# A change to a kernel

A Trainium2 kernel in raw Bass. Each change is traced through the code before it is run; then its result is given, and at the end why.

## The inputs

From the reference program:

~~~python
D_MODEL = 1024
BATCH = 1
SEQ = 1024
DEPTH = 1
CHUNK = 64
S5_WIDTH = 512
S5_GROUP = 16
S5_GROUPS = S5_WIDTH // S5_GROUP
S5_STATE = 64
CONV_WIDTH = 512
CONV_K = 3
ATTN_HEADS = 8
HEAD_DIM = 64
ATTN_WIDTH = ATTN_HEADS * HEAD_DIM
Q_BLOCK = 128
N_BRANCH = 3
MIX_WIDTH = S5_WIDTH + CONV_WIDTH + ATTN_WIDTH
D_FF = 4 * D_MODEL
IN_WIDTH = S5_WIDTH + 3 * CONV_WIDTH + 3 * ATTN_WIDTH + ATTN_HEADS + N_BRANCH * D_MODEL
EPS = 1e-6
NEG_INF = -1e30
N_HEADS = 4
MIX_W = N_HEADS * HEAD_DIM
N_BRANCH_2 = 4
ATT_LEFT_CHUNKS = 8
ATT_BAND = (ATT_LEFT_CHUNKS + 1) * CHUNK
REL_MAX = 256
REL_SIZE = REL_MAX + CHUNK
NEG_BIG = -1e30
HG_BLOCK = 16
LOG_FLOOR = 1e-30
GM_BLOCK = 128
GM_GROUPS = N_HEADS
GM_GROUP_W = MIX_W // GM_GROUPS
CONV_W = 4
LRU_C = 8.0
FFN_HIDDEN = ((8 * D_MODEL // 3 + 255) // 256) * 256
IN_SIZES = [MIX_W] * 11 + [N_BRANCH_2 * D_MODEL]
IN_COLS = sum(IN_SIZES)
_first_inputs = second_inputs
_narrow_inputs = second_inputs
def setup_inputs(seed=0):
    out = dict(first_inputs(seed))
    for name, value in second_inputs(seed + 1).items():
        if name != "x":
            out[name + "_2"] = value
    return out
def setup_inputs(seed=0):
    import zlib
    import numpy as np
    out = dict(_drawn_inputs(seed))
    spreads = {}
    factors = {'b_gate': 8.0,
     's5_a_re': 8.0,
     's5_b_re': 3.307,
     's5_b_im': 3.329,
     's5_c_re': 3.293,
     's5_c_im': 3.295}
    for name, (base, spread) in spreads.items():
        noise = np.random.default_rng([zlib.crc32(name.encode()), seed]).standard_normal(out[name].shape)
        drawn = base * np.exp(spread * noise) if base else spread * noise
        out[name] = __import__('jax').numpy.asarray(drawn.astype(out[name].dtype))
    for name, factor in factors.items():
        out[name] = (out[name] * factor).astype(out[name].dtype)
    return out
~~~

## The kernel

This version passes the check below. Parts that the changes do not touch are left out, as marked.

~~~python
import math
from contextlib import ExitStack, contextmanager
import numpy as np
import concourse.bass as bass
from concourse import mybir
from concourse.alu_op_type import AluOpType as ALU
P = 128
L = 1024
D = 1024
KT = D // P
HALF = 512
HD = 64
# ... lines 13 to 15 left out
T = 8
CH = L // T
FOX_HEADS = 8
FF1 = 4096
# ... lines 20 to 22 left out
HID2 = 2816
# ... lines 24 to 35 left out
VEC_NAMES = (("g_pre_mix", 8), ("g_post_mix", 8), ("g_pre_mlp", 8), ("g_post_mlp", 8), ("b_gate", 24),
             ("conv_w", 12), ("a_re", 16), ("a_im", 16), ("log_dt", 16),
             ("norm_mix_pre", 8), ("norm_mix_post", 8), ("norm_ffn_pre", 8), ("norm_ffn_post", 8),
# ... lines 39 to 46 left out
class Lane:
    def __init__(self, engine, sem, start):
        self.engine, self.sem = engine, sem
# ... lines 50 to 54 left out
    def after(self, *marks):
        for m in marks:
            if m is not None:
                self.engine.wait_ge(m[0], m[1])
        return self.engine
    def then(self, *marks):
        return self.after((self.sem, self.n), *marks)
    def mark(self, instruction):
        instruction.then_inc(self.sem, self.unit)
        self.n = self.n + self.unit
        self.here += self.unit
        return (self.sem, self.n)
    def last(self):
        return (self.sem, self.n)
    def turn_ago(self, mark):
        return (self.sem, mark[1] - self.per)
class Count(Lane):
    def __init__(self, sem, unit=16):
        self.sem, self.unit = sem, unit
        COUNTERS.append(self)
        self.n = self.here = self.per = 0
@contextmanager
def loop(nc, turns, per):
    start = {c: c.n for c in per}
    fixed = {c: c.n for c in COUNTERS if c not in per}
    with nc.Fori(0, turns) as i:
# ... lines 81 to 84 left out
        assert all(c.n is fixed[c] for c in fixed), [c.sem.name for c in fixed if c.n is not fixed[c]]
# ... lines 86 to 91 left out
def _build(nc, ctx, t, out):
# ... lines 93 to 101 left out
    def sem(name):
        return ctx.enter_context(nc.semaphore(name))
    def scratch(name, shape):
        return nc.dram_tensor(name, shape, F32, kind="Internal").ap()
    proj1, proj2 = scratch("proj1", (N1, P, L)), scratch("proj2", (N2, P, L))
    mixed1 = scratch("mixed1", (12, P, L))
# ... lines 108 to 113 stand in the diff
    s5_u = scratch("s5_u", (4 * P, T, CH))
    V = Lane(nc.vector, sem("vector"), 1024)
    A = Lane(nc.scalar, sem("scalar"), 1024)
    G = Lane(nc.gpsimd, sem("gpsimd"), 1024)
    PE = Lane(nc.tensor, sem("tensor"), 1024)
    load = Count(sem("load"))
    store = Count(sem("store"))
    loads = [Count(sem(f"load{n}")) for n in range(2)]
    stores = [Count(sem(f"store{n}")) for n in range(2)]
    outs = [Count(sem(f"out{n}")) for n in range(2)]
    x_in_sem = [Count(sem(f"x_in{n}")) for n in range(KT)]
    u_in = [Count(sem(f"u_in{n}")) for n in range(4)]
    s5_in = Count(sem("s5_in"))
    dl_in = Count(sem("dl_in"))
    lru_in = Count(sem("lru_in"))
    hg_in = [Count(sem(f"hg_in{n}")) for n in range(2)]
    glu_in = [Count(sem(f"glu_in{n}")) for n in range(2)]
    qk_in = Count(sem("qk_in"))
    v_in = Count(sem("v_in"))
# ... lines 133 to 139 stand in the diff
    class Woven:
        def __init__(self, tiles, n_tiles, points):
            self.tiles, self.n_tiles, self.points = tiles, n_tiles, points
# ... lines 143 to 189 left out
    bank = [ctx.enter_context(nc.psum_tensor(f"bank{i}", [P, HALF], F32)) for i in (6, 7)]
    act_hi = sb(ctx, "act_hi", [P, KT, L], F32R)
    act_lo = sb(ctx, "act_lo", [P, KT, L], F32R)
# ... lines 193 to 198 left out
    G.mark(G.then().affine_select(out=ident[:], in_=ident[:], compare_op=ALU.not_equal, fill=1.0, base=0,
                                  pattern=[[-1, P]], channel_multiplier=1))
    G.mark(G.then().memset(causal[:], 0.0))
    G.mark(G.then().affine_select(out=causal[:], in_=causal[:], compare_op=ALU.is_ge, fill=-1e30, base=0,
                                  pattern=[[-1, P]], channel_multiplier=1))
# ... lines 204 to 211 left out
    def split_unit(b, slot, fills, pieces=1):
        nc.scalar.wait_ge(s_raw[slot], 16 * fills)
        nc.scalar.wait_ge(s_mm, b + 1)
        nc.scalar.copy(whi[:, slot, :], raw[:, slot, :]).then_inc(s_whi, 1)
# ... lines 216 to 230 left out
    def products(i, base, per_turn, n_out, tiles, rhs, evict, ahead=False, own=None):
        packed = n_out * tiles == 8 * per_turn
        for o in range(n_out):
            at = (used["blocks"] + o) % 2
            reads, out_pair = pair_read[at], pair[at]
            for k in range(tiles):
# ... lines 237 to 239 left out
                if w == 0:
                    if not ahead and (own is None or n // 8 + 1 < own):
                        split_unit(b + 1, 1 - slot, i * (per_turn // 2) + ((base + n // 8 + 1) // 2 + 1))
                    if own is None or n // 8 + 1 < own:
# ... lines 244 to 249 left out
                for n_pass, (wt, a) in enumerate(((w_hi, hi), (w_hi, lo), (w_lo, hi))):
                    for h in range(2):
                        last = nc.tensor.matmul(out_pair[:, h * HALF:(h + 1) * HALF], wt, a[:, h * HALF:(h + 1) * HALF],
# ... lines 253 to 280 left out
    pair_read = [Count(sem(f"pair_read{n}"), 1) for n in range(2)]
# ... lines 282 to 301 left out
    def spread_inv_sqrt(rstd, scale, mark, g=1, rows=False, between=None):
        t_ = tok[:, 0:L // P * g]
        if rows:
# ... lines 305 to 307 left out
            V.mark(V.then().reduce_sum(t_, r3, AX.X))
            V.mark(V.then().tensor_scalar(t_, t_, scale, EPS, ALU.mult, ALU.add))
        else:
            V.mark(V.after(mark).tensor_scalar(t_, wide[:, 0:L // P * g], scale, EPS, ALU.mult, ALU.add))
        a = A.mark(A.after(V.last()).activation(t_, t_, ACT.Sqrt))
        v = V.mark(V.after(a).reciprocal(t_, t_))
        if between:
            between()
        for h in range(2):
# ... lines 317 to 322 left out
            spread = A.mark(A.after(PE.mark(last)).copy(rstd[:, h * HALF:(h + 1) * HALF],
                                                        wide[:, h * HALF:(h + 1) * HALF]))
        return spread
    class TwoBlocks:
# ... lines 327 to 332 left out
        def tile(self, o, h, k):
            b = self.base + o
            slot, half = b % 2, slice(h * HALF, (h + 1) * HALF)
# ... lines 336 to 365 left out
        def evicted(self, o, h, evict):
            at = self.pairs[o]
            evict(o, slice(h * HALF, (h + 1) * HALF), pair[at][:, h * HALF:(h + 1) * HALF], self.ready[o, h],
# ... lines 369 to 375 left out
    def half_root(n, ps, scale, mark, rows=None):
        tk = tok[:, 4 * n:4 * n + 4]
        if rows is not None:
# ... lines 379 to 393 left out
    def bridge(tail, tail_evict, y, squares, x, x_ready, sq, gain, out_dram, next_gain, head=None, head_evict=None,
               last_square=None):
        halves = [slice(h * HALF, (h + 1) * HALF) for h in range(2)]
# ... lines 397 to 413 left out
        added, split, done = {}, {}, {0: [], 1: []}
        lag = (2, KT)
        def add(h, k):
            yk, half = y[:, k, halves[h]], halves[h]
# ... lines 418 to 424 stand in the diff
                SP.wait_ge(*added[h, k])
                stores[k % 2].mark(SP.dma_start(out_dram[k][:, half], yk))
                return
            V.mark(V.after(y_scale[h]).tensor_tensor(yk, yk, bank[h][:], ALU.mult))
            added[h, k] = V.mark(V.then(x_ready[k]).scalar_tensor_tensor(yk, yk, col(gain, k), x(k)[:, half],
                                                                        ALU.mult, ALU.add))
            if h:
                SP.wait_ge(*added[1, k])
                stores[k % 2].mark(SP.dma_start(out_dram[k], y[:, k, :]))
        def step(h, k):
# ... lines 435 to 437 left out
            if not next_gain:
                return
            g = col(next_gain, k)
            a = A.mark(A.after(added[h, k]).activation(act_hi[:, k, half], yk, ACT.Copy, scale=g))
            split[h, k] = V.mark(V.after(a).scalar_tensor_tensor(act_lo[:, k, half], yk, g,
                                                                 act_hi[:, k, half].bitcast(F32),
# ... lines 444 to 453 left out
        for k in range(KT):
            step(0, k)
            if k == (1 if next_gain else 0):
                if next_gain:
# ... lines 458 to 460 left out
            if k == 2:
                half_sums(bank[1][:], squares[:, halves[1]], True, False, summed)
                sums = half_sums(bank[1][:], last_square[0], False, True, last_square[1])
            if k == 3:
                root = half_root(1, bank[1][:], 1.0 / D, sums)
            if k == 5:
                y_scale[1] = half_spread(1, bank[1][:], root)
        if next_gain:
# ... lines 469 to 471 left out
        for k in range(KT):
            step(1, k)
            if next_gain and k == 0:
                root = half_root(2, sides[0], 1.0 / D, done[0][-1], rs[:, halves[0]])
            if next_gain and k == 2:
                spread = half_spread(2, sides[0], root)
            if next_gain and k == 3:
                rs_ready = A.mark(A.after(spread).copy(rs[:, halves[0]], sides[0]))
        if next_gain:
            V.after(rs_ready)
            head.evicted(0, 0, head_evict)
# ... lines 483 to 489 left out
            V.after(A.mark(A.after(spread).copy(rs[:, halves[1]], sides[1])))
            for o, h in ((0, 1), (1, 0), (1, 1)):
                head.evicted(o, h, head_evict)
# ... lines 493 to 516 left out
    def transposes(dst, src, n, width, src_mark, rows=P, free=None, between=None, after=None):
        done = free
        for j0 in range(0, n, 4):
# ... lines 520 to 523 left out
            for j in range(m):
                dst_j = bank[0][:, j * width:(j + 1) * width]
                if rows == P:
                    last = nc.tensor.transpose(dst_j, src(j0 + j), ident[:])
                else:
                    last = nc.tensor.matmul(dst_j, src(j0 + j), ident[0:rows, 0:rows], start=True, stop=True)
            ready = PE.mark(last)
            done = A.mark(A.after(ready).copy(dst[:, j0:j0 + m, :], bank[0][:, 0:m * width]
# ... lines 532 to 570 left out
    def attention(heads, tiles, src, rows, stored, mixed, row0, head_bias, add_bias, name, beside, first_queue=nc.sync):
# ... lines 572 to 728 left out
        loaded, diagonal, read, parts = {}, {}, {}, []
# ... lines 730 to 764 left out
    def s5(first_two, first_evicts, w, stored):
        RE, IM = 0, 1
        with ExitStack() as keep:
# ... lines 768 to 856 left out
            early = small()
            got = None
            with ExitStack() as at:
# ... lines 860 to 873 left out
                for k in range(KT):
# ... lines 875 to 884 left out
                    if k == KT - 1:
                        sums = [half_sums(bank[h][:], squares[:, halves[h]], True, True, added[k]) for h in range(2)]
# ... lines 887 to 1109 left out
            gated = {}
# ... lines 1111 to 1193 left out
    def hgrn(constants, stored):
# ... lines 1195 to 1197 left out
        with ExitStack() as at:
# ... lines 1199 to 1370 left out
            sigmoids, gated = silus(0)
            logs_done = decays(0, logs(0, sigmoids, gated))
            point(8)
            for i in range(2):
# ... lines 1375 to 1380 left out
                if i == 0:
                    sigmoids, gated = silus(1)
# ... lines 1383 to 1401 left out
    def gmlp(at, ops, x):
# ... lines 1403 to 1423 left out
        for k in range(2):
            a = A.mark(A.then().activation(sq[:, k, :], v[:, k, :], ACT.Square))
            sums = row_sums(sq[:, k, :], k, 2, a)
# ... lines 1427 to 1459 left out
        for mark in freed:
# ... lines 1461 to 1472 left out
        convolved, read = [], None
# ... lines 1474 to 1517 left out
    class Operands:
        def __init__(self, at, n_in, name):
            self.hi, self.lo = (sb(at, name + n, [P, n_in, L], F32R) for n in "hl")
# ... lines 1521 to 1526 left out
        def split_turned(self, n, at):
            src = self.hi[:, at, :].bitcast(F32).rearrange("p (j m) -> p m j", j=T)
# ... lines 1529 to 1531 left out
        def split(self, first, end):
            for n in range(first, end):
                hi, lo = self.hi[:, n, :], self.lo[:, n, :]
                a = A.mark(A.after(self.arrived[n]).copy(hi, lo.bitcast(F32)))
                self.ready[n] = V.mark(V.after(a).tensor_tensor(lo, lo.bitcast(F32), hi.bitcast(F32), ALU.subtract))
        def split_of(self, n, src, mark):
            a = A.mark(A.after(mark).copy(self.hi[:, n, :], src))
            self.ready[n] = V.mark(V.after(a).tensor_tensor(self.lo[:, n, :], src, self.hi[:, n, :].bitcast(F32),
                                                            ALU.subtract))
    def merge(ops, proj, gate_row, branches, gate_bias, gates, sums, parts, stored, rows_stored, late_splits):
        tiles = 12 // branches if branches == 3 else 2
        n_out = KT * branches
        fetched, opened, high = {}, {}, {}
# ... lines 1545 to 1549 left out
        def open_gate(o):
            g, br = gates[o % branches], o % branches
            bias = col(gate_bias, 8 * br + o // branches) if gate_bias else 0.0
            opened[o] = A.mark(A.after(fetched[o]).activation(g, g, ACT.Sigmoid, bias=bias))
# ... lines 1554 to 1558 left out
        def evict(i, o, psum, ready, read):
            block, br = o // branches, o % branches
            part, g, m = parts[br % 2], gates[br], sums[block % len(sums)]
            if o == (2 if branches == 4 else 0):
                V.after(*rows_stored())
            if br == 0:
                done = read(V.then(ready, opened[o]).tensor_tensor(m, g, psum[:], ALU.mult))
            else:
                free = (G.sem, G.n - (branches == 4 and br > 1))
                done = read(V.then(ready, opened[o], free).tensor_tensor(part, g, psum[:], ALU.mult))
# ... lines 1569 to 1576 left out
            if br == branches - 1:
                high[block] = A.mark(A.after(V.last()).copy(act_hi[:, block, :], m))
            later = len(sums) > 1
            if br == (0 if later else branches - 1) and block >= later or o == n_out - 1 and later:
                b = block - (later and br == 0)
                V.mark(V.after(high[b]).tensor_tensor(act_lo[:, b, :], sums[b % len(sums)], act_hi[:, b, :].bitcast(F32),
# ... lines 1583 to 1592 left out
    mixed_in = [Count(sem(f"mixed_in{n}")) for n in range(12)]
    gate_in = [Count(sem(f"gate_in{n}")) for n in range(4)]
    class Late:
        def __init__(self, at, name):
            self.sq, self.sq_r = twins(at, name + "q", [P, L])
            self.squares, self.squares_r = twins(at, name + "ss", [P, L])
            self.hh, self.hl = sb(at, name + "hh", [P, 8, L], F32R), sb(at, name + "hl", [P, 8, L], F32R)
            self.x, self.x_r = twins(at, name + "v", [P, 2, L])
            self.y, self.y_r = twins(at, name + "y", [P, KT, L])
        def square_row(self, h, n):
            return (self.x[:, 0, 0:HALF], self.x[:, 0, HALF:L], self.sq[:, 0:HALF])[h + n]
    def mix_out(late, x_dram, gain, out_dram, next_gain, head_evict):
        y, sq, squares = late.y, late.sq, late.squares
# ... lines 1606 to 1608 left out
        x_ready = [x_in_sem[k].mark(SP.dma_start(late.hl[:, k, :].bitcast(F32), x_dram[k])) for k in range(KT)]
# ... lines 1610 to 1616 left out
        def tail_evict(o, half, psum, ready, read):
            dst = y[:, 6 + o, half]
            a = read(A.after(ready).copy(dst, psum))
# ... lines 1620 to 1625 left out
        bridge(TwoBlocks(KT, act_rhs, split=True), tail_evict, y, squares, lambda k: late.hl[:, k, :].bitcast(F32), x_ready,
               late.square_row, gain, out_dram, next_gain, TwoBlocks(KT, act_rhs, called=True), head_evict, last_square)
    def hidden_out(late, hidden, o, index, mark):
        SP.wait_ge(*mark)
        return hid_out[o].mark(SP.dma_start(hidden[index], late.x[:, o, :]))
    def first_hidden(late, hidden, gated):
        x = late.x
        def relu2(o, half, psum, ready, read):
            v = read(V.after(ready).scalar_tensor_tensor(x[:, o, half], psum, 0.0, rs[:, half], ALU.max, ALU.mult))
            a = A.mark(A.after(v).activation(x[:, o, half], x[:, o, half], ACT.Square))
            if half.start:
                hidden_out(late, hidden, o, o, a)
        def swiglu(o, half, psum, ready, read):
            v = read(V.after(ready).tensor_tensor(x[:, o, half], psum, rs[:, half], ALU.mult))
            if o == 0:
                A.mark(A.after(v).activation(x[:, 0, half], x[:, 0, half], ACT.Silu))
            else:
                v = V.mark(V.after(v, A.last()).tensor_tensor(x[:, 1, half], x[:, 0, half], x[:, 1, half], ALU.mult))
# ... lines 1644 to 1650 stand in the diff
        pairs = pairs_in_all - 2
        base = used["units"]
        V.after(*(s.last() for s in stores))
        A.after(*(s.last() for s in stores))
        stored = {}
        def evict_relu2(i, o, psum, ready, read):
# ... lines 1657 to 1659 left out
            hidden_out(late, hidden, o, 2 + o, a)
        def evict_swiglu(i, o, psum, ready, read):
# ... lines 1662 to 1664 left out
            else:
                v = V.mark(V.after(v, A.last()).tensor_tensor(x[:, 1, :], x[:, 0, :], x[:, 1, :], ALU.mult))
                hidden_out(late, hidden, 1, 1, v)
        T2, T1, T4, T3 = range(4)
        roles = ((0, H0), (T3,), (T2,), (1, H0), (T1,), (T4,), (1, H1), (0, H1))
        def operand(of, r, k):
            if len(r) == 1:
                return of[:, 2 * r[0] + k // 2, k % 2 * HALF:(k % 2 + 1) * HALF]
            return of[:, 4 * r[0] + k, r[1]]
        def two_tiles(of, r, j, n):
            if len(r) == 1:
                return of[:, 2 * r[0] + j, 0:n * HALF].rearrange("p (m c) -> p m c", c=HALF)
            return of[:, 4 * r[0] + 2 * j:4 * r[0] + 2 * j + n, r[1]]
        def side(of, r):
            return (act_hi, act_lo)[of] if len(r) == 2 else (hh, hl)[of]
        t_src = {T1: lambda k: y[:, k, H1], T2: lambda k: y[:, k, H0],
                 T3: lambda k: y[:, k + 4, H1], T4: lambda k: y[:, k + 4, H0]}
        scaled_at, summed_at, b_ready = {}, {}, {}
        def scale_row(k):
            scaled_at[k] = A.mark(A.after(V.last()).activation(y[:, k, :], y[:, k, :], ACT.Copy, scale=col(act_gain, k)))
        def differences(k):
            y0, y1 = y[:, k, :], y[:, k + 4, :]
            summed_at[T3, k] = V.mark(V.after(scaled_at[k]).scalar_tensor_tensor(
                y1[:, H1], y1[:, H1], col(act_gain, k + 4), y0[:, H1], ALU.mult, ALU.subtract))
            summed_at[T1, k] = V.mark(nc.vector.tensor_tensor(y0[:, H1], y0[:, H1], y0[:, H0], ALU.subtract))
            summed_at[T2, k] = V.mark(V.then().tensor_tensor(y0[:, H0], y0[:, H0], y1[:, H1], ALU.add))
        def fourth(k):
            y0, y1 = y[:, k, :], y[:, k + 4, :]
            summed_at[T4, k] = V.mark(V.after(summed_at[T2, k]).scalar_tensor_tensor(
                y1[:, H0], y1[:, H0], col(act_gain, k + 4), y0[:, H0], ALU.mult, ALU.subtract))
        def t_high(i, k):
            return A.mark(A.after(summed_at[i, k]).copy(operand(hh, (i,), k), t_src[i](k)))
        def t_low(i, k, high):
            b_ready[i, k] = V.mark(V.after(high).tensor_tensor(operand(hl, (i,), k), t_src[i](k),
                                                               operand(hh, (i,), k).bitcast(F32), ALU.subtract))
        first = base + 2
        n_groups = len(groups)
        total = pairs + 4 * n_groups - 1
        last = total - 1
        first_m = [sum(groups[:g]) // 2 for g in range(n_groups)]
        a, b, c, d = (pair[at][:, half] for at in range(2) for half in (H0, H1))
        w_free, sums_of, high_of, weights, done = {}, {}, {}, {}, {}
        def group_of(q):
            return (q - pairs) // 4
        def tiles_of(q):
            return 4 if q < pairs else groups[group_of(q)] // 2
        def ring(q, p):
            w = tiles_of(q) * P
            if p > 2:
                slot, at = (first + (p > 4)) % 2, (p - 3) % 2 * HALF
                return whi[:, slot, at:at + w], wlo[:, slot, at:at + w]
            if q == 0 and p == 2:
                return late.y_r[:, 4, H1], late.y_r[:, 5, H1]
            if q == 0:
                row = (late.sq_r, late.squares_r)[p]
            elif q < pairs:
                row = late.y_r[:, (0, 1, 5)[p], :]
            elif p < 2:
                row = late.x_r[:, p, :]
            else:
                row = late.y_r[:, 5, :] if q == pairs else rs_r
            return row[:, 0:w], row[:, HALF:HALF + w]
        sum_at = {4: wide[:, H0], 2: wide[:, H1], 1: bank[0][:], 6: bank[1][:]}
        def place_free(q, p):
# ... lines 1729 to 1731 left out
                if p == 2:
                    return [b_ready[T3, 0], b_ready[T3, 1]]
                return [(s_mm, first + (1 if p < 5 else 2))]
# ... lines 1735 to 1741 stand in the diff
        def quarters(q):
            u, w = first + 2 * q, tiles_of(q) * P
            r0, r1 = raw[:, u % 2, :], raw[:, (u + 1) % 2, :]
# ... lines 1745 to 1749 left out
        def w_sum(q, p):
            a11, a12, a21, a22 = quarters(q)
            w = tiles_of(q) * P
            to, s1, s2 = (sum_at[n][:, 0:w] for n in (p, 4, 2))
            if p == 1:
                raw_here(nc.vector, q)
                m = V.then(*(() if q else bridge_done)).tensor_tensor(to, a11, a21, ALU.subtract)
            elif p == 4:
                m = V.then().tensor_tensor(to, a21, a22, ALU.add)
            elif p == 2:
                m = V.then().tensor_tensor(to, s1, a11, ALU.subtract)
            else:
                m = V.then(high_of[q, 2]).tensor_tensor(to, a12, s2, ALU.subtract)
            sums_of[q, p] = V.mark(m)
        def w_high(q, p):
# ... lines 1765 to 1768 left out
            src = {0: a11, 3: a12, 5: a22}[p] if p in (0, 3, 5) else sum_at[p][:, 0:tiles_of(q) * P]
            high_of[q, p] = A.mark(nc.scalar.copy(ring(q, p)[0], src))
# ... lines 1771 to 1809 left out
        second = products(0, base, 2, 2, KT, act_rhs, evict_swiglu if gated else evict_relu2, own=2)
# ... lines 1811 to 1813 left out
        high = {}
        for k in range(4):
            differences(k)
            high[T3, k] = t_high(T3, k)
        bridge_done = [PE.last(), G.last(), A.last()]
        for k in range(4):
            t_low(T3, k, high[T3, k])
# ... lines 1821 to 1828 left out
        for k in range(4):
            high[T2, k] = t_high(T2, k)
# ... lines 1831 to 1836 left out
        for k in range(4):
            high[T1, k] = t_high(T1, k)
# ... lines 1839 to 1841 left out
        for k in range(4):
            t_low(T2, k, high[T2, k])
        w_high(0, 4)
        w_low(0, 4)
        for k in range(4):
            t_low(T1, k, high[T1, k])
# ... lines 1848 to 1854 left out
        def fourth_sums():
            for k in range(4):
                fourth(k)
                high[T4, k] = t_high(T4, k)
                if k:
                    t_low(T4, k - 1, high[T4, k - 1])
                if k == 2:
                    w_high(1, 0)
                    w_low(1, 0)
            t_low(T4, 3, high[T4, 3])
            w_low(0, 6)
# ... lines 1866 to 1872 stand in the diff
            PE.after(weights[q, p])
            if p == 0:
                PE.after(a_read[q - 1] if q else entered[0])
# ... lines 1876 to 1885 left out
            r = roles[p]
            n = tiles_of(q)
            for k in range(n):
                if q == 0 and len(r) == 1:
# ... lines 1890 to 1895 stand in the diff
                    mm = nc.tensor.matmul(at, wt, act, start=k == 0 and n_pass == 0 and p < 2,
                                          stop=k == n - 1 and n_pass == 2, skip_group_check=True)
            if p in (4, 6):
# ... lines 1899 to 1902 left out
        def seeds(q, p):
            if p == 0:
                a_to_b[q] = A.mark(A.after(done[q, 0], b_read[q - 1] if q else entered[2]).copy(b, a))
            elif p == 2:
                b_to_c[q] = A.mark(A.after(done[q, 2], c_read[q - 1] if q else entered[1]).copy(c, b))
        def scaled_into(to, psum, part):
            if gated:
                return V.mark(nc.vector.tensor_tensor(to, psum, rs[:, part], ALU.mult))
            return V.mark(nc.vector.scalar_tensor_tensor(to, psum, 0.0, rs[:, part], ALU.max, ALU.mult))
        def out_row(q, o, n, row, mark):
            SP.wait_ge(*mark)
            stored[n] = row_store(q, o).mark(SP.dma_start(hidden[n], row))
        def rows_of(q):
            if gated:
                return y[:, 4, :] if q % 2 else sq[:], y[:, 2 + q % 2, :]
            return (sq[:], y[:, 4, :]) if q % 2 else (y[:, 2, :], y[:, 3, :])
        def row_store(q, o):
            return hid_out[q % 2 if gated else 2 * (q % 2) + o]
# ... lines 1921 to 1923 left out
        def inner(q, p):
            x0, x1 = rows_of(q)
            if p == 1:
                d_mid[q] = A.mark(A.after(done[q, 1], c_mid.get(q - 1), d_read.get(q - 1)).copy(t7, d))
            elif p == 2:
                b_read[q] = A.mark(nc.scalar.copy(tu, b))
            elif p == 3:
                V.after(done[q, 3], None if gated else row_store(q, 0).last())
                a_read[q] = scaled_into(x0[:, H0], a, H0)
            elif p == 4:
                V.after(done[q, 4], d_mid[q], row_store(q, 1).last())
                c_mid[q] = V.mark(nc.vector.tensor_tensor(x1[:, H1], t7, c, ALU.add))
            elif p == 5:
                V.after(done[q, 5], b_read[q], row_store(q, 1).last())
                d_read[q] = V.mark(nc.vector.tensor_tensor(x1[:, H0], tu, d, ALU.add))
            elif p == 6:
                V.after(done[q, 6])
                c_read[q] = scaled_into(x0[:, H1], c, H1)
                rs_read[0] = c_read[q]
                later[q, 0] = A.mark(A.after(c_read[q]).activation(x0, x0, ACT.Silu if gated else ACT.Square))
            if p == later_of_4_5(q):
                V.then()
                m = scaled_into(x1, x1, slice(0, L))
                if not gated:
                    later[q, 1] = A.mark(A.after(m).activation(x1, x1, ACT.Square))
# ... lines 1949 to 1951 left out
        def finish(q):
            x0, x1 = rows_of(q)
            if not gated:
                V.after(later[q, 0])
                half_sums_of(q + 2, x0, x1)
                return
            m = V.mark(V.after(later[q, 0]).tensor_tensor(x1, x0, x1, ALU.mult))
            out_row(q, 1, q + 2, x1, m)
            if q % 2:
# ... lines 1961 to 1989 stand in the diff
            def into(dst, psum, n, fresh):
                V.after(done[q, n])
                if fresh and g == 0:
                    return V.mark(nc.vector.tensor_copy(dst, psum))
                return V.mark(V.then().tensor_tensor(dst, dst, psum, ALU.add))
            if p == 1:
                if g == 0 and i == 1:
                    V.after(*(s.last() for s in hid_out))
                if g == 0 and i == 3:
                    V.after(hid_sum.last())
                d_mid[q] = into(r1[:, H1], d, 1, True)
            elif p == 2:
                V.after(b_to_c[q])
                b_read[q] = into(r1[:, H0], b, 2, True)
            elif p == 3:
                a_read[q] = into(r0[:, H0], a, 3, True)
            elif p == 4:
                c_mid[q] = into(r1[:, H1], c, 4, False)
            elif p == 5:
                d_read[q] = into(r1[:, H0], d, 5, False)
            elif p == 6:
                c_read[q] = into(r0[:, H1], c, 6, True)
                if g == n_groups - 1:
                    squared(r0, c_read[q])
            if p == later_of_4_5(q) and g == n_groups - 1:
                squared(r1, V.last())
        squared_at = []
        def squared(row, mark):
# ... lines 2018 to 2024 stand in the diff
            if len(r) == 1:
                SP.wait_ge(*sum_stored[m + count - 1])
                src = sums[m:m + count, :, r[0] // 2, r[0] % 2 * HALF:(r[0] % 2 + 1) * HALF]
            else:
                for t_ in range(2 * m + r[0], 2 * (m + count) + r[0], 2):
                    SP.wait_ge(*(stored[t_] if t_ in stored else first_stored[1 if gated else t_ % 2]))
                src = hidden.rearrange("(m s) p l -> m s p l", s=2)[m:m + count, r[0], :, r[1]]
            return src.rearrange("m p c -> p m c")
# ... lines 2033 to 2038 stand in the diff
                here[g, n, j] = hid_in[j][n].mark(SP.dma_start(to, src))
        def load_early(g, n):
            for j in range(2):
                SP.wait_ge(*(role_ready[g - 1, n, j] if g else done[0, 0]))
                to = two_tiles(waiting[n], roles[7], j, min(2, groups[g] // 2 - 2 * j)).bitcast(F32)
                src = role_source(g, n, j)
                here[g, n, j] = hid_in[j][n].mark(SP.dma_start(to, src))
        def split_role(g, n, mark=None):
            r, kt = roles[n], groups[g] // 2
            for j in range(2):
                count = min(2, kt - 2 * j)
                hi, lo = (two_tiles(side(of, r), r, j, count) for of in range(2))
                src = (two_tiles(waiting[n], roles[7], j, count) if n in waiting else lo).bitcast(F32)
                m = A.mark(A.after(here[g, n, j], mark).copy(hi, src))
                role_ready[g, n, j] = V.mark(V.after(m).tensor_tensor(lo, src, hi.bitcast(F32), ALU.subtract))
        x_ready = {}
        after = used["units"] + 2 * total
        next_group = {pairs - 1 + 4 * g: g for g in range(n_groups)}
        def period(q):
            first_two, third = [(q, 0), (q, 1)], [(q - 1, 6)] if q else []
# ... lines 2059 to 2065 stand in the diff
                product(n, p)
                seeds(n, p)
                if n in next_group and p not in waiting:
                    load_role(next_group[n], p, done[n, p])
                if (n, p) == (last, 6):
                    split_unit(after + 1, 1 - after % 2, (after + 1) // 2 + 1)
                (inner if n < pairs else outer)(n, p)
                if q == 0 and p == 2:
# ... lines 2074 to 2097 stand in the diff
                    else:
                        split_role(opened_last, 7)
                if q == pairs and p == 2:
# ... lines 2101 to 2106 left out
                elif n == last:
                    if len(roles[p]) == 1:
                        SP.wait_ge(*done[last, p])
                        for k in (2 * roles[p][0], 2 * roles[p][0] + 1):
                            x_ready[k] = x_in_sem[k].mark(SP.dma_start(hl[:, k, :].bitcast(F32), x_dram[k]))
                    if p == 4:
                        split_unit(after, after % 2, after // 2 + 1)
# ... lines 2114 to 2121 stand in the diff
        V.after(done[last, 6])
        kt = groups[-1] // 2
        def tail_rhs(o, k):
            row = k if k < kt else 4 + k - kt
            if o == 0:
                for n in ((0, 7) if k < kt else (3, 6)):
                    PE.after(role_ready[n_groups - 1, n, (row % 4) // 2])
            return act_hi[:, row, :], act_lo[:, row, :]
# ... lines 2130 to 2137 left out
        tail = TwoBlocks(2 * kt, tail_rhs, split=True, final=not next_gain)
        bridge(tail, tail_evict, y, squares, lambda k: hl[:, k, :].bitcast(F32), x_ready,
               late.square_row, gain, out_dram, next_gain,
               TwoBlocks(KT, act_rhs, called=True) if next_gain else None, head_evict, last_square)
# ... lines 2142 to 2211 left out
        advance(n, n)
        next(merging)
    with ExitStack() as at:
# ... lines 2215 to 2221 stand in the diff
        buf = sb(at, "p2", [P, 2, L])
        stored = {row: outs[row - AQ].last() for row in (AQ, AQ + 1)}
        rows = [AK, AV, AK + 1, AV + 1, *range(BQ, N2)]
# ... lines 2225 to 2227 left out
        with Woven(products(0, used["units"], 52, 52, KT, act_rhs, evict), 52 * KT, 1) as w:
            with ExitStack() as early:
                hgrn_const, constants_beside = hgrn_constants(early)
# ... lines 2231 to 2241 left out
            next(merging)
        advance(52, 52)
        next(merging)
# ... lines 2245 to 2251 stand in the diff
def _tiles(w):
    k, n = w.shape
    return w.reshape(k // P, P, n // P, P).transpose(2, 0, 1, 3)
# ... lines 2255 to 2259 left out
def _stream(x):
# ... lines 2261 to 2275 left out
    n = HID2 // P
# ... lines 2277 to 2283 left out
def _lay_out(x):
# ... lines 2285 to 2287 left out
    v = {
        "g_pre_mix": cols(x["g_pre_mix"]), "g_post_mix": cols(x["g_post_mix"]), "g_pre_mlp": cols(x["g_pre_mlp"]),
        "g_post_mlp": cols(x["g_post_mlp"]), "b_gate": cols(x["b_gate"]), "conv_w": cols(x["conv_w"]),
        "a_re": pairs(x["s5_a_re"]), "a_im": pairs(x["s5_a_im"]),
        "log_dt": np.repeat(x["s5_log_dt"].reshape(PAIRS, 2).T, S5_P, axis=0),
        "norm_mix_pre": cols(x["norm_mix_pre_2"]), "norm_mix_post": cols(x["norm_mix_post_2"]),
        "norm_ffn_pre": cols(x["norm_ffn_pre_2"]), "norm_ffn_post": cols(x["norm_ffn_post_2"]),
# ... lines 2295 to 2336 left out
~~~

## The check

Each version is built for the chip and then run in the instruction-level simulator with its race detector on. The run must end, and the outputs must be finite and agree with the reference within bounds. A version can fail by a data race, a semaphore race, a deadlock, NaN or inf, wrong values, a read of memory that it has not written, or a refusal by the build. The simulator fills memory that was never written with NaN and refuses most reads of bytes that still belong to an earlier tile. The race detector takes semaphore waits and drains, with what follows from them, as order. Queue order serves between TensorE's matmuls and transposes, except in the row-tile case below; on another engine it does not order a compute instruction's write after an earlier compute instruction's read, whatever the distance. It also counts as data races, when nothing orders them, two engines on one PSUM bank and 32-partition quadrant, reads included; two matmuls from different row tiles of one tiling mode into one bank and quadrant; and two Pool instructions in which different Q7 cores both read or both write the same 16 partitions, the cores being counted from each operand's start partition. A wait on an engine's compute instruction covers its earlier compute instructions. Most reads of SBUF or PSUM bytes last written under another tensor's name are refused, padding included.

## Change 1, to the kernel above

~~~diff
--- before.py
+++ after.py
@@ -108,6 +108,7 @@
     mixed2 = scratch("mixed2", (8, P, L))
     x0, x1, x2, x3 = (scratch(n, (KT, P, L)) for n in ("x0", "x1", "x2", "x3"))
     hidden1, hidden2 = scratch("hidden1", (FF1 // P, P, L)), scratch("hidden2", (HID2 // P, P, L))
+    splits1, splits2 = scratch("splits1", (FF1 // P // 2, P, 2, L)), scratch("splits2", (HID2 // P // 2, P, 2, L))
     sums1, sums2 = scratch("sums1", (FF1 // P // 2, P, 2, L)), scratch("sums2", (HID2 // P // 2, P, 2, L))
     fox_cum = scratch("fox_cum", (FOX_HEADS, L))
     fox_log = scratch("fox_log", (P, L * FOX_HEADS // P))
@@ -133,7 +134,7 @@
     x0_out = Count(sem("x0_out"))
     bias_load = [Count(sem(f"bias{n}")) for n in range(2)]
     hid_out = [Count(sem(f"hid_out{n}")) for n in range(4)]
-    hid_sum = Count(sem("hid_sum"))
+    hid_sum, hid_split = Count(sem("hid_sum")), Count(sem("hid_split"))
     hid_in = [[Count(sem(f"hid_in{m}{n}")) for n in range(KT)] for m in range(2)]
     SP = nc.sync
     background = []
@@ -418,7 +419,7 @@
             if not next_gain:
                 scaled = V.mark(V.after(y_scale[h], x_ready[k]).scalar_tensor_tensor(yk, yk, col(gain, k), bank[h][:],
                                                                                      ALU.mult, ALU.mult))
-                if k in (0, 2, 4, 6):
+                if k % 4 < 3:
                     added[h, k] = G.mark(G.after(scaled, x_ready[k]).tensor_tensor(yk, yk, x(k)[:, half], ALU.add))
                 else:
                     added[h, k] = V.mark(V.then().tensor_tensor(yk, yk, x(k)[:, half], ALU.add))
@@ -1644,7 +1645,7 @@
                 if half.start:
                     hidden_out(late, hidden, 1, 0, v)
         return swiglu if gated else relu2
-    def mlp(late, x_dram, gain, out_dram, next_gain, act_gain, hidden, sums, groups, gated, head_evict=None):
+    def mlp(late, x_dram, gain, out_dram, next_gain, act_gain, hidden, sums, splits, groups, gated, head_evict=None):
         sq, squares, hh, hl, x, y = late.sq, late.squares, late.hh, late.hl, late.x, late.y
         H0, H1 = slice(0, HALF), slice(HALF, L)
         pairs_in_all = sum(groups) if gated else sum(groups) // 2
@@ -1735,7 +1736,7 @@
             if q == 1 and p < 3:
                 return [b_ready[T2, 1], b_ready[T1, 1], b_ready[T4, 1], done[0, 2] if p == 2 else None]
             if q == pairs and p < 2:
-                return [x_read[0], done[q - 1, p]]
+                return [hid_split.last(), done[q - 1, p]]
             if q == pairs + 1 and p == 2:
                 return [rs_read[0], done[q - 1, 2]]
             return [done[q - 1, p]]
@@ -1866,7 +1867,7 @@
         entered = {0: pair_read[0].last(), 1: pair_read[1].last(), 2: pair_read[0].last()}
         a_to_b, b_to_c, a_read, c_mid, c_read, d_mid, d_read, b_read = ({} for _ in range(8))
         t7, tu = squares[:, H0], squares[:, H1]
-        x_read, rs_read = [None], [None]
+        sum_split, rs_read, x_r = [None], [None], late.x_r
         def product(q, p):
             at = (a, d, b, a, c, d, c)[p]
             hi, lo = ring(q, p)
@@ -1890,6 +1891,8 @@
                     PE.after(b_ready[r[0], k])
                 if q >= pairs and (q - pairs) % 4 == 0 and k % 2 == 0:
                     PE.after(role_ready[group_of(q), p, k // 2])
+                    if p in (4, 5) and split_ahead(group_of(q)):
+                        PE.after(role_ready[group_of(q), p, 1])
                 w_hi, w_lo = (w[:, k * P:(k + 1) * P] for w in (hi, lo))
                 b_hi, b_lo = operand(side(0, r), r, k), operand(side(1, r), r, k)
                 for n_pass, (wt, act) in enumerate(((w_hi, b_hi), (w_hi, b_lo), (w_lo, b_hi))):
@@ -1961,29 +1964,38 @@
                 V.then()
                 half_sums_of((q + 2) // 2, y[:, 2, :], x1)
         sum_stored = {}
+        split_stored = {}
+        def split_ahead(g):
+            return g < n_groups - 1
         def half_sums_of(m, even, odd):
             def to(i):
                 return y[:, 6 + i // 2, i % 2 * HALF:(i % 2 + 1) * HALF]
-            V.after(hid_sum.last())
+            V.after(hid_sum.last(), sum_split[0])
             V.mark(nc.vector.tensor_tensor(to(T3), odd[:, H1], even[:, H1], ALU.subtract))
             V.mark(nc.vector.tensor_tensor(to(T1), even[:, H1], even[:, H0], ALU.subtract))
             V.mark(V.then().tensor_tensor(to(T2), even[:, H0], to(T3), ALU.add))
             v = V.mark(V.then().tensor_tensor(to(T4), odd[:, H0], to(T2), ALU.subtract))
             SP.wait_ge(*v)
             sum_stored[m] = hid_sum.mark(SP.dma_start(sums[m], y[:, 6:8, :]))
-            return v
+            if m >= first_m[-1]:
+                return
+            src = y[:, 6:8, :].rearrange("p s c -> p (s c)")[:, HALF:3 * HALF]
+            high = A.mark(A.after(hid_split.last(), v, *first_stored).copy(x_r[:, 0, :], src))
+            low = V.mark(V.after(high).tensor_tensor(x_r[:, 1, :], src, x_r[:, 0, :].bitcast(F32), ALU.subtract))
+            sum_split[0] = low
+            SP.wait_ge(*low)
+            split_stored[m] = hid_split.mark(SP.dma_start(splits[m], x_r[:].bitcast(F32)))
         early = [0] if gated else [0, 1]
         first_stored = [s.last() for s in hid_out]
         early_in = {}
         def early_load(m):
             for s in first_stored:
                 SP.wait_ge(*s)
-            if x_read[0]:
-                SP.wait_ge(*x_read[0])
+            SP.wait_ge(*hid_split.last())
             early_in[m] = [hid_in[n][0].mark(SP.dma_start(x[:, n, :], hidden[2 * m + n])) for n in range(2)]
         def early_sums(m):
             V.after(*early_in[m])
-            x_read[0] = half_sums_of(m, x[:, 0, :], x[:, 1, :])
+            half_sums_of(m, x[:, 0, :], x[:, 1, :])
         def outer(q, p):
             g, i = group_of(q), (q - pairs) % 4
             r0, r1 = y[:, 2 * i, :], y[:, 2 * i + 1, :]
@@ -2018,7 +2030,7 @@
             m = A.mark(A.after(mark, *squared_at[-1:]).activation(sq[:], row, ACT.Square))
             squared_at.append(G.mark(G.after(m).tensor_tensor(squares[:], squares[:], sq[:], ALU.add)))
         here, role_ready = {}, {}
-        waiting = {4: act_hi, 5: act_lo}
+        waiting = {0: act_hi, 1: act_lo}
         def role_source(g, n, j):
             r, kt = roles[n], groups[g] // 2
             m, count = first_m[g] + 2 * j, min(2, kt - 2 * j)
@@ -2033,6 +2045,14 @@
         def load_role(g, n, *marks):
             for m in marks:
                 SP.wait_ge(*m)
+            if n in (4, 5) and split_ahead(g):
+                m, t_ = first_m[g], roles[n][0]
+                SP.wait_ge(*split_stored[m + 3])
+                for j, half in ((0, hh), (1, hl)):
+                    to = half[:, 2 * t_:2 * t_ + 2, :].rearrange("p s (m c) -> p (s m) c", c=HALF).bitcast(F32)
+                    src = splits[m:m + 4, :, j, (H0, H1)[n - 4]].rearrange("m p c -> p m c")
+                    role_ready[g, n, j] = hid_in[j][n].mark(SP.dma_start(to, src))
+                return
             for j in range(2):
                 to = two_tiles(side(1, roles[n]), roles[n], j, min(2, groups[g] // 2 - 2 * j)).bitcast(F32)
                 src = role_source(g, n, j)
@@ -2059,7 +2079,7 @@
             if q == last:
                 return [*first_two, *third, (q, 2), (q, 3), (q, 4), (q, 5), (q, 6)]
             return [*first_two, *third, (q, 2), (q, 3), *((q, p) for p in ((5, 4) if q else (4, 5)))]
-        split_late = {(0, 0): 2, (0, 1): 3, (-1, 6): 5, (0, 2): 4, (0, 5): 6}
+        split_late = {0: 2, 1: 3, 6: 5, 2: 4, 5: 6}
         for q in range(total):
             changing, opened, opened_last = (next_group.get(n) for n in (q, q - 1, q - 2))
             for n, p in period(q):
@@ -2074,24 +2094,24 @@
                     fourth_sums()
                 if q and p == 0:
                     w_low(q, 4)
-                    if q % 2 == 0 and q // 2 <= len(early):
-                        early_sums(early[q // 2 - 1])
                 if q and p == 6 and n < last:
                     w_high(q, 6)
                 if q and p == 2:
                     w_low(q, 6)
+                    if 2 <= q < 2 + len(early):
+                        early_sums(early[q - 2])
                     if q <= pairs and not gated:
                         rows_out(q - 1)
-                if changing is not None and p in (3, 5):
-                    split_role(changing, 0 if p == 3 else 1)
-                if opened is not None and (n - q, p) in split_late:
-                    split_role(opened, split_late[n - q, p], done[q - 1, 5])
+                if changing is not None and p in (1, 2):
+                    split_role(changing, p - 1, done[q, p - 1])
+                if opened is not None and p in split_late and not (p in (6, 2) and split_ahead(opened)):
+                    split_role(opened, split_late[p])
                 if 0 < q < pairs - 1 and p == 3:
                     finish(q - 1)
                 if p == 4 and 0 <= q - (pairs - (1 if gated else 0)) < 2:
                     finish(q - (1 if gated else 2))
                 if q + 2 in next_group and p in (0, 1):
-                    load_early(next_group[q + 2], 4 + p)
+                    load_early(next_group[q + 2], p)
                 if opened_last == n_groups - 1 and p in (0, 5):
                     if p == 0:
                         load_role(opened_last, 7, *(role_ready[opened_last, r, j] for r in waiting for j in range(2)))
@@ -2114,8 +2134,8 @@
                         fetch_unit(after + 2, after % 2)
             if q < last:
                 w_fetch(q + 1)
-            if q % 2 == 0 and q // 2 < len(early):
-                early_load(early[q // 2])
+            if 1 <= q < 1 + len(early):
+                early_load(early[q - 1])
         advance(2 * total, 2 * total)
         PE.after(a_read[last], b_read[last], c_read[last], d_read[last])
         A.after(done[last, 6])
@@ -2215,7 +2235,7 @@
         late = Late(at, "f1")
         SP.wait_ge(*x0_out.last())
         mix_out(late, x0, "g_post_mix", x1, "g_pre_mlp", first_hidden(late, hidden1, False))
-        mlp(late, x1, "g_post_mlp", x2, "norm_mix_pre", "g_pre_mlp", hidden1, sums1, (8, 8, 8, 8), False,
+        mlp(late, x1, "g_post_mlp", x2, "norm_mix_pre", "g_pre_mlp", hidden1, sums1, splits1, (8, 8, 8, 8), False,
             first_rows(proj2, AQ, late.x))
         barrier()
     with ExitStack() as at:
@@ -2245,7 +2265,7 @@
     with ExitStack() as at:
         late = Late(at, "f2")
         mix_out(late, x2, "norm_mix_post", x3, "norm_ffn_pre", first_hidden(late, hidden2, True))
-        mlp(late, x3, "norm_ffn_post", out, None, "norm_ffn_pre", hidden2, sums2, (8, 8, 6), True)
+        mlp(late, x3, "norm_ffn_post", out, None, "norm_ffn_pre", hidden2, sums2, splits2, (8, 8, 6), True)
     for s, n in ((0, (used["units"] + 2) // 2), (1, (used["units"] + 1) // 2)):
         SP.wait_ge(s_raw[s], 16 * n)
     barrier()
~~~

### Trace

**1. The hunks, in order.**
- a. New DRAM `splits1` (16,P,2,L) and `splits2` (11,P,2,L).
- b. New semaphore `hid_split`.
- c. `bridge.add`: GpSimd adds for k = 0,1,2,4,5,6 instead of 0,2,4,6.
- d. `mlp` takes `splits`.
- e. `place_free(pairs, p<2)` waits on `hid_split.last()` instead of `x_read[0]`.
- f. `x_read` gives way to `sum_split` and `x_r`.
- g. `product`: extra PE wait on `role_ready[g,p,1]` for p = 4,5.
- h. `half_sums_of` splits the middle of `y[:,6:8]` into `x_r[:,0]` and `x_r[:,1]`, then stores to `splits[m]`. `early_load` waits on `hid_split`.
- i. `waiting` holds roles 0,1 instead of 4,5.
- j. `load_role` loads roles 4,5 from `splits` into `hh` and `hl` on `hid_in[j][n]`.
- k. `split_late` is keyed by p only and loses the mark `done[q-1,5]`.
- l. `early_sums` and `early_load` move. `split_role(changing, p-1, done[q,p-1])` runs at p = 1,2.
- m. Call sites.

**2. Numbers.** First MLP: `pairs_in_all` = 16, `pairs` = 14, `total` = 29, `next_group` = {13,17,21,25}, `first_m` = [0,4,8,12]. Gated MLP: `pairs` = 20, `next_group` = {19,23,27}, `first_m` = [0,4,8].

**3. Layout of the split.** `to(i)` puts T2,T1 in `y[:,6]` and T4,T3 in `y[:,7]`. Flat columns `HALF:3*HALF` are therefore T1 then T4, 1024 wide, matching `x_r[:,0,:]`. `roles[4]` = (T1,) takes H0 and `roles[5]` = (T4,) takes H1. The destination `(s m) c` puts tile k at row 2t + k//2, column half k%2, which is what `operand` reads. Every split-ahead group has 4 tiles. The indices agree.

**4. Do the dictionary keys exist when looked up?** `split_stored[m]` exists for m < 12, or m < 8 when gated. `finish(q)` makes m = q+2.
- Group 0 needs key 3 at n = 13, made in period 2.
- Group 2 needs key 11 at n = 21, made in period 10.
- Gated: m = 3 comes from q = 5 and m = 7 from q = 13, both before period 19.

Every lookup resolves, so the build raises nothing here.

**5. The staging in `x`.**
- The ACT copy waits on `hid_split.last()`, `v` and `first_stored`. That covers the previous store, the readers of `x` in the early case (`v` is the last of them), and the first hidden stores.
- `low` waits on `high`, and SP waits on `low`.
- The next `half_sums_of` waits on `sum_split[0]` before it rewrites `y[:,6:8]`.

Order in the first MLP:
- End of period 1: `early_load(0)`. `hid_split.last()` is 0 there, a trivial wait.
- `finish(0)` in period 1 (p = 3, q = 1) runs earlier than that and makes m = 2. So the count is already 16 and the wait is real, which corrects the line above.
- Period 2: `early_sums(0)` at p = 2, then `finish(1)` at p = 3. Its copy waits on the m = 0 store.
- End of period 2: `early_load(1)` waits on count 48.
- Period 3: `early_sums(1)` at p = 2 comes before `finish(2)`.

No split lands between an early load and its use. `x` and `x_r` come from `twins`, whose lines are left out.

**6. `hid_split` as a semaphore.** Each store follows `low`, `low` follows `high`, and `high` waited on the full previous count. One DMA is in flight at a time, so each wait value has one meaning.

**7. `hid_in[j][0]`.** `early_load` and `load_early(g,0)` now share it. The first `load_early` runs at q = 11 after `done[0,0]` only. In period 3 VectorE waited on `early_in`, and SP later waits on `v`, which follows that. The earlier increment is therefore ordered. For later groups `role_ready[g-1,n,j]` covers the previous load.

**8. Early staging of roles 0,1.**
- At q = 11 the sources for group 0 are hidden tiles 0..7, and SP waits on `stored` or `first_stored`.
- The target is the role 7 place, (0,H1) of `act_hi` or `act_lo`. Products p = 0..6 never read role 7.
- For g = 1 the load is at q = 15, and `role_ready[0,n,j]` was set in period 13.
- `split_role(changing,0,done[q,0])` writes role 0's place after its last reader. For p = 2, `done[q,1]` frees T3.
- Role 7 of the last group loads after roles 0 and 1 are split.

These close.

**9. Re-keyed `split_late`.** In an opened period q the order is (q,0), (q,1), (q−1,6), (q,2), (q,3), (q,5), (q,4). The keys hit the same five positions as before.
- Role 6 is loaded at (q−1,6) and split at p = 5.
- For split-ahead groups, roles 5 and 4 are skipped.
- For the last group they load into `lo` after `done[n,p]` at n = 25 and split from there.

The dropped mark `done[q-1,5]` is replaced by `here`, because the load follows `done[n,p]` of that role's last reader. Roles 2 and 3 are covered the same way.

**10. Loads from `splits`.**
- `load_role(g,4,done[n,4])` overwrites both `hh` and `hl` after the last PE reader.
- PE waits on j = 0 (k = 0) and j = 1 through the new line.
- `hid_in[j][4]` is used once per group. The next use follows `done`, which follows those PE waits.
- `split_stored[m+3]` covers all four tiles only if it is the latest store. Emission order is 2,0,3,1,4…, so the counts are m2 = 16, m0 = 32, m3 = 48, m1 = 64. For group 0, SP waits for 48, which does not include m = 1.
- SP itself, however, later executes `SP.wait_ge(*low)` for m = 4, and that `high` waited on count 64. This happens in period 3, long before period 13.
- Gated: m = 1 comes from `finish(1)` in period 2 at p = 3, after m = 0, so the order is ascending.

The gap closes through that chain.

**11. Who frees `y[:,6:8]` for `outer`?** At i = 3, g = 0, `outer` waits on `hid_sum` on VectorE. The new readers are `high` and `low`.
- The last `low` is m = 11.
- The later `half_sums_of(12)` waits on `sum_split[0]` on VectorE.
- Gated: m = 8 follows in the same way.

This is ordered.

**12. Ring use of `x_r` at q = pairs.** `place_free` waits on the last split store. The old `x_read[0]` is implied, since every store follows the early `v`. No split follows, because later m ≥ `first_m[-1]`. How `place_free` is consumed (`w_high`, `w_low`) is in lines left out.

**13. GpSimd adds in `bridge`.**
- Adds for k = 0,1,2 now follow one another on Pool.
- All operands are SBUF and start at partition 0, so each Q7 core keeps its own 16 partitions.
- The rows `yk` are disjoint, and each add waits on `scaled`.
- Stores use `stores[k % 2]`. With the wait `added[h,k]` before each store, the semaphore use is unchanged in count. The final waits on it are left out.

**14. Deadlock.**
- ACT waits on `hid_split` stores that SP issues after `low`, which is earlier in program order.
- `split_role` at p = 1 waits on `done[q,0]`, which is already emitted.
- All new waits point backwards in emission order, so no cycle forms.

**15. Weighing.** No fault is certain on the printed lines. The riskiest new access is group 0's read of `splits[1]` under a wait for count 48. It is closed by `A.after(hid_split.last(), ...)` of the next split followed by `SP.wait_ge(*low)`. Next comes the reuse of `x` under the name `x_r`, which rests on `twins`. The forecast is a pass.

Verdict before the run: it passes the check (chance of passing: 72 in 100).

### Result

The version passed the check.

## Why change 1 passed

A near version read memory that it had not written, or went out of bounds:

~~~text
RuntimeError: Attempt to read data for sbuf tensor f1v (id: 67) accessed memory that's potentially conflicting with
  - f1v_r (line 97, 
~~~

From that version to this one:

~~~diff
--- before.py
+++ after.py
@@ -1985,5 +1985,5 @@
             sum_split[0] = low
             SP.wait_ge(*low)
-            split_stored[m] = hid_split.mark(SP.dma_start(splits[m], x[:]))
+            split_stored[m] = hid_split.mark(SP.dma_start(splits[m], x_r[:].bitcast(F32)))
         early = [0] if gated else [0, 1]
         first_stored = [s.last() for s in hid_out]
~~~

The change holds where the new split is staged in `late.x`, which has two names: `self.x, self.x_r = twins(at, name + "v", [P, 2, L])`. The check states the deciding rule: most reads of SBUF or PSUM bytes last written under another tensor's name are refused.

`high` writes `x_r[:, 0, :]` and `low` writes `x_r[:, 1, :]`, so both rows were last written as `x_r`. The store keeps that name: `SP.dma_start(splits[m], x_r[:].bitcast(F32))`. The near version stored `x[:]`, and its message names the pair, a read of `f1v` conflicting with `f1v_r`. With `Late(at, "f1")` these are likely `x` and `x_r` of the first MLP, since the lines of `twins` are left out. The message names no instruction, but the store is the only line that differs. The waits are the same in both versions, so this is a naming fault and not an ordering fault.

The reverse direction also holds. `early_load` rewrites `x[:, n, :]` under `x` after `SP.wait_ge(*hid_split.last())`, and `early_sums` reads those rows only after `early_in[m]`. No split is emitted between the two.

On the chip both forms likely move the same bytes (not run).

The trace in hindsight. Steps 5 and 10 carried the forecast through the `hid_split` chain, which the near version shares: counts 16, 32, 48, 64 for m = 2, 0, 3, 1 recount correctly. No step checked which name the store reads; steps 5 and 15 left that to `twins`. The run settles it for the simulator.

- Step 5: "`hid_split.last()` is 0 there" is false; it is 16, as the step itself corrected.
- Step 8: "the sources for group 0 are hidden tiles 0..7" is false. Role 0 reads tiles 0, 2, 4, 6; role 1 is `(T3,)` and reads `sums` after `sum_stored`.
- Step 7: "after `done[0,0]` only" leaves out the waits that `role_source` puts on SP before the load.
- Step 12: "every store follows the early `v`" is false. In the first MLP the store of m = 2 is emitted before `early_sums(0)`, and those of m = 0 and m = 3 before `early_sums(1)`. The last store, on which `place_free` waits, does follow both, so the conclusion stands.

Steps 12 and 13 rested on left-out lines: the consumer of `place_free` and the final waits on `stores`.

To carry over. When a change reuses a buffer that has two tensor names as staging, check each read, the outgoing DMA included, against the name of the last write to those bytes. Semaphore order alone does not satisfy that check.
